# A change to a kernel

A Trainium2 kernel in raw Bass. Each change is traced through the code before it is run; then its result is given, and at the end why.

## The inputs

From the reference program:

~~~python
D_MODEL = 1024
BATCH = 1
SEQ = 128
DEPTH = 1
DEC_BATCH = 1
DEC_SEQ = 128
PAST_LEN = 128
GRID_W = 64
N_HEADS = 8
HEAD_K = D_MODEL // N_HEADS
HEAD_V = D_MODEL // N_HEADS
HGRN_K = N_HEADS * HEAD_K
HGRN_V = N_HEADS * HEAD_V
CHUNK = 16
CONV_DIM = D_MODEL // 2
CONV_WIDTH = 31
N_EXPERTS = 64
N_GROUPS = 8
TOPK_GROUPS = 4
TOP_K = 8
EXPERT_FF = 256
SHARED_FF = 256
ROUTED_SCALE = 2.5
N_MOD = 6
EPS = 1e-6
IN_COLS = 3 * HGRN_K + 2 * HGRN_V + 2 * CONV_DIM + 2 * D_MODEL
kernel_name = 'hybrid_hgrn2_conformer_moe_prefix_diffusion'
_drawn_inputs = setup_inputs
def setup_inputs(seed: int = 0) -> dict:
    key = jax.random.key(seed)
    ks = jax.random.split(key, 32)
    def nrm(k, shape, scale):
        return jax.random.normal(k, shape, jnp.float32) * scale
    d = D_MODEL
    return {
        'x_prompt': nrm(ks[0], (BATCH, SEQ, d), 1.0),
        'x_sample': nrm(ks[1], (DEC_BATCH, DEC_SEQ, d), 1.0),
        'state_hgrn': nrm(ks[2], (DEC_BATCH, DEPTH, 2, N_HEADS, HEAD_K, HEAD_V), 0.3),
        'c': nrm(ks[3], (DEC_BATCH, d), 1.0),
        'c_ctx': nrm(ks[4], (d,), 1.0),
        'w_ada': nrm(ks[5], (DEPTH, d, N_MOD * d), 0.5 * d ** -0.5),
        'b_ada': nrm(ks[6], (DEPTH, N_MOD * d), 0.02),
        'norm1_g': 1.0 + nrm(ks[7], (DEPTH, d), 0.02),
        'w_in': nrm(ks[8], (DEPTH, d, IN_COLS), d ** -0.5),
        'hgrn_lb_logits': nrm(ks[9], (DEPTH, 2, HGRN_K), 0.5),
        'hgrn_norm_g': 1.0 + nrm(ks[10], (DEPTH, HGRN_V), 0.02),
        'w_proj_hgrn': nrm(ks[11], (DEPTH, HGRN_V, d), HGRN_V ** -0.5),
        'conv_dw_w': nrm(ks[12], (DEPTH, CONV_WIDTH, CONV_DIM), CONV_WIDTH ** -0.5),
        'conv_dw_b': nrm(ks[13], (DEPTH, CONV_DIM), 0.02),
        'conv_norm_g': 1.0 + nrm(ks[14], (DEPTH, CONV_DIM), 0.02),
        'conv_norm_b': nrm(ks[15], (DEPTH, CONV_DIM), 0.02),
        'w_proj_conv': nrm(ks[16], (DEPTH, CONV_DIM, d), CONV_DIM ** -0.5),
        'w_out': nrm(ks[17], (DEPTH, d, d), d ** -0.5),
        'norm2_g': 1.0 + nrm(ks[18], (DEPTH, d), 0.02),
        'w_router': nrm(ks[19], (DEPTH, d, N_EXPERTS), d ** -0.5),
        'router_bias': nrm(ks[20], (DEPTH, N_EXPERTS), 0.01),
        'w_expert_gate_up': nrm(ks[21], (DEPTH, N_EXPERTS, d, 2 * EXPERT_FF), d ** -0.5),
        'w_expert_down': nrm(ks[22], (DEPTH, N_EXPERTS, EXPERT_FF, d), EXPERT_FF ** -0.5),
        'w_shared_gate_up': nrm(ks[23], (DEPTH, d, 2 * SHARED_FF), d ** -0.5),
        'w_shared_down': nrm(ks[24], (DEPTH, SHARED_FF, d), SHARED_FF ** -0.5),
        'final_norm_g': 1.0 + nrm(ks[25], (d,), 0.02),
    }
def setup_inputs(seed=0):
    import zlib
    import numpy as np
    out = dict(_drawn_inputs(seed))
    spreads = {}
    factors = {'state_hgrn': 8.0,
     'norm1_g': 2.875,
     'hgrn_norm_g': 6.231,
     'conv_dw_b': 19.177,
     'conv_norm_g': 29.614,
     'conv_norm_b': 37.912,
     'final_norm_g': 7.965,
     'norm2_g': 4.464,
     'router_bias': 3.184}
    for name, (base, spread) in spreads.items():
        noise = np.random.default_rng([zlib.crc32(name.encode()), seed]).standard_normal(out[name].shape)
        drawn = base * np.exp(spread * noise) if base else spread * noise
        out[name] = jnp.asarray(drawn.astype(out[name].dtype))
    for name, factor in factors.items():
        out[name] = (out[name] * factor).astype(out[name].dtype)
    return out
~~~

## The kernel

This version passes the check below. Parts that the changes do not touch are left out, as marked.

~~~python
from contextlib import ExitStack
import concourse.bass as bass
from concourse import mybir
from concourse.alu_op_type import AluOpType as ALU
ACT = mybir.ActivationFunctionType
F32 = mybir.dt.float32
F32R = mybir.dt.float32r
I32 = mybir.dt.int32
U32 = mybir.dt.uint32
AX = mybir.AxisListType.X
P = 128
D = 1024
KD = D // P
NS = 2
T = NS * P
H = 8
NE = 64
FF = 256
TOPK = 8
ROUTED_SCALE = 2.5
# ... lines 21 to 27 left out
FIXED, WIDE, MIDDLE, NARROW = 6, 3, 25, 30
FIRST_FIXED = NE - FIXED
RANKED = NE - FIXED
FIXED_STEPS = FIXED // 2
ONE, TWO, MIX, FOUR = (128,), (64, 64), (64, 32, 32), (32, 32, 32, 32)
STEPS = [TWO] * FIXED_STEPS + [FOUR, TWO, TWO, TWO, FOUR, TWO, TWO, FOUR, ONE, TWO, ONE, FOUR, ONE, TWO, TWO, FOUR, TWO, TWO, FOUR, TWO, TWO, MIX, FOUR]
NSTEPS = len(STEPS)
ITEMS_OF = [len(step) for step in STEPS]
SLOTS_OF = [[(sum(step[:j]), width) for j, width in enumerate(step)] for step in STEPS]
# ... lines 37 to 39 left out
NX = 36
NR = RANKED + NX
# ... lines 42 to 47 left out
NCHUNK = 18
SHARED_STEP, SHARED_DOWN = 18, 20
CHUNK_NO = {}
for n_step, n_items in enumerate(ITEMS_OF):
    if n_step == SHARED_STEP:
        CHUNK_NO["shared gate and up", 0] = len(CHUNK_NO)
        CHUNK_NO["shared gate and up", 1] = len(CHUNK_NO)
    if n_step == SHARED_DOWN:
        CHUNK_NO["shared down"] = len(CHUNK_NO)
    for n_part in range(3):
# ... lines 58 to 65 stand in the diff
assert len(CHUNK_NO) % NCHUNK >= EXTRA_PLACES
C_ID, C_MASK = 0, P
C_TRI = C_MASK + LEVELS * P
C_TRIE = C_TRI + P
C_LT = C_TRIE + NE
C_ECOL = C_LT + 64
C_SUM = C_ECOL + 1
C_KEY = C_SUM + NS
C_KEYCOL = C_KEY + NE
C_ALL = C_KEYCOL + 1
# ... lines 76 to 84 left out
class Own:
    def __init__(self, eng, sem):
        self.eng, self.sem, self.n = eng, sem, 0
    def mark(self, instruction):
        instruction.then_inc(self.sem, 1)
        self.n += 1
        return self.n
    def wait(self, n=None):
        self.eng.wait_ge(self.sem, self.n if n is None else n)
    def step(self, instruction):
        self.mark(instruction)
        self.wait()
def build(nc, A, outs):
    y_prompt, y_sample, new_state = outs
    ctx = ExitStack()
    with ctx:
        def at(name, kb, shape, dt=F32):
            return nc.alloc_sbuf_tensor_at(name, shape, dt, offset=BASE + int(kb * KB))
        def sem(name):
            return ctx.enter_context(nc.semaphore(name))
# ... lines 105 to 129 left out
        consts = at("consts", 189, [P, C_ALL])
# ... lines 131 to 138 left out
        w_r = at("w_r", 181, [P, KD, NE])
        c_pad = at("c_pad", 205, [P, KD, 32])
        mod_cols = at("mod_cols", 205, [NS * KD, 2 * P])
# ... lines 142 to 153 stand in the diff
        act_t = at("act_t", 189.5, [P, 2, P])
        act_r = at("act_r", 190.5, [P, 2 * P])
        sil = at("sil", 191.5, [P, 2 * P])
        y_hi = [at(f"y_hi{i}", 197 + 2 * i, [P, 512], F32R) for i in range(2)]
        y_lo = [at(f"y_lo{i}", 176 + 2 * i, [P, 512], F32R) for i in range(2)]
        pos_i = at("pos_i", 205, [P, NS, NR + 4])
        comb_i = at("comb_i", 206, [P, NS, NR + 4])
# ... lines 161 to 163 left out
        e_row = at("e_row", 196.5, [P, NR + 4], I32)
        act_s = at("act_s", 104, [P, 2, T])
        sil_s = at("sil_s", 185, [P, 2, T])
# ... lines 167 to 175 stand in the diff
        def pb(name):
            return ctx.enter_context(nc.psum_tensor(name, [P, 512], F32))
        bank = [pb(f"bank{i}") for i in range(8)]
        y_acc = [[bank[4 + 2 * s + h] for h in range(2)] for s in range(NS)]
        ident = consts[:, C_ID:C_ID + P]
# ... lines 181 to 200 left out
        nwork = small[0:1, 162:163].bitcast(I32)
# ... lines 202 to 204 left out
        s_chunk = [sem(f"chunk_loaded{i}") for i in range(NCHUNK)]
# ... lines 206 to 214 left out
        proj_ready = sem("proj_ready")
        act_evac, dve_evac = sem("act_evac"), sem("dve_evac")
# ... lines 217 to 233 left out
        s_shift, bcol_ready, bcol_done, brow_ready, brow_done = map(sem, ("shift_rows_loaded", "router_shift_ready", "router_shift_copied", "router_shift_rows_ready", "router_shift_rows_copied"))
        lg_done, inv_rms2_done, diag_inv_done = sem("logits_done"), sem("inverse_rms_done"), sem("inverse_rms_diag_done")
        h_hi_done, t1_ready, t1_evac = sem("h2_hi_done"), sem("x1_by_token_ready"), sem("x1_by_token_copied")
# ... lines 237 to 239 left out
        s_x1_kept, s_x1_back = sem("x1_stored"), sem("x1_loaded")
        g2_ready, g2_evac = sem("gate2_ready"), sem("gate2_evac")
        s_g2_kept, s_g2_back = sem("gate2_stored"), sem("gate2_loaded")
# ... lines 243 to 248 stand in the diff
        gu_done, sil_ready, act_ready = sem("gu_halves_done"), sem("sil_ready"), sem("act_ready")
        t_ready, t_evac = sem("act_t_ready"), sem("act_t_evac")
# ... lines 251 to 254 left out
        w_ada, w_in = A["w_ada"][0], A["w_in"][0]
# ... lines 256 to 271 left out
        number = {name: n for n, (name, _) in enumerate(blocks)}
# ... lines 273 to 283 left out
        def tile_of(name):
            src = blocks[number[name]][1]
# ... lines 286 to 289 left out
        def place_of(number):
            return number % NCHUNK
        def chunk_loaded(eng, step, part, item):
            number = CHUNK_NO[step, part, item]
            eng.wait_ge(s_chunk[place_of(number)], 16 * (number // NCHUNK) + 16)
        def extra_place(b, part, item):
            return 6 * b + 2 * part + item
        def extra_loaded(eng, i, b, part, item):
            eng.wait_ge(s_chunk[extra_place(b, part, item)], i * 16 + 16 * (LOADS_BEFORE_EXTRAS + 1 - NIT))
        def gu_tile(place):
            return chunk[place][:, :].rearrange("p (k f) -> p k f", k=4)
# ... lines 301 to 317 left out
        def fill_bank(name, j=0):
            return bank[fill_no[name, j] % 4]
# ... lines 320 to 327 left out
        def evacuated(eng, name, j=0):
            eng.wait_ge(fills[fill_no[name, j]][2], fills[fill_no[name, j]][3])
        def filled(eng, name, j=0):
            eng.wait_ge(proj_ready, fill_no[name, j] + 1)
# ... lines 332 to 347 left out
        score = r(NS * NE).rearrange("p (s e) -> p s e", s=NS)
# ... lines 349 to 358 left out
        mask = r(NS * NE).rearrange("p (s e) -> p s e", s=NS)
        comb = r(NS * NE).rearrange("p (s e) -> p s e", s=NS)
        wsum = r(2)
        wrec = r(2)
# ... lines 363 to 371 left out
        hot = r(NR)
        hot2 = r(NX)
        hotb = r(NR)
# ... lines 375 to 381 stand in the diff
            n = eng.value_load(nwork, min_val=0, max_val=NX)
            with eng.If(n > 0):
# ... lines 384 to 400 left out
        def _(sp):
            sp.dma_start(x_tok[:, 0, :], A["x_prompt"][0]).then_inc(s_x, 16)
            for x, dst in loads_small[0::2]:
                sp.dma_start(dst, x).then_inc(s_rows, 16)
            sp.dma_start(x_tok[:, 1, :], A["x_sample"][0]).then_inc(s_x, 16)
            for n, (name, src) in enumerate(blocks):
# ... lines 407 to 409 left out
                sp.dma_start(tile_of(name), src).then_inc(s_w[place[name]], 16)
                if name == "ph1":
                    filled(sp, "gb1", 1)
                    sp.dma_start(s0[:, :, :], A["state_hgrn"][0, 0].rearrange("a h k v -> k (a h) v")).then_inc(s_s0, 16)
                if name == "ph1":
                    released(sp, "pc")
                    sp.dma_start(w_r[:, :, :], A["w_router"][0].rearrange("(k p) e -> p k e", p=P)).then_inc(s_wr, 16)
                    sp.dma_start(consts_x[:, :], A["consts_x"]).then_inc(s_cstx, 16)
            def load_part(number, part, e):
                src = dn_src[e] if part == 2 else gu_src[e][:, 4 * part:4 * part + 4, :]
                dst = (dn_tile if part == 2 else gu_tile)(place_of(number))
                sp.dma_start(dst, src).then_inc(s_chunk[place_of(number)], 16)
# ... lines 422 to 424 left out
            sp.dma_start(A["mod_rows"], mod_cols[:, :]).then_inc(s_g2_kept, 16)
            def load_fixed(number):
                step, part, item = CHUNK_AT[number]
                load_part(number, part, FIRST_FIXED + sum(ITEMS_OF[:step]) + item)
            def mod_row(m, s):
                return A["mod_rows"].rearrange("(k s) (m c) -> s m k c", s=NS, m=2)[s:s + 1, m].broadcast_to([P, KD, P])
            for number in range(NCHUNK):
# ... lines 432 to 443 left out
                    sp.wait_ge(merged, 4)
                if number == 13:
# ... lines 446 to 456 stand in the diff
                    return
                if CHUNK_AT[number] == "shared down":
                    sp.wait_ge(shared_done, 1)
                    return
                step, part, item = CHUNK_AT[number]
                if part == 2:
                    sp.wait_ge(dn_done, 2 * step + 2)
                else:
                    sp.wait_ge(gu_done, 2 * step + 1 + part)
            def load_ranked(place, part, e):
                if part == 2:
                    src, dst = dn_src[bass.ds(e, 1)].rearrange("a p c d -> (a p) c d"), dn_tile(place)
                else:
                    src, dst = gu_src[bass.ds(e, 1)][:, :, 4 * part:4 * part + 4, :].rearrange("a p k f -> (a p) k f"), gu_tile(place)
                sp.dma_start(dst, src).then_inc(s_chunk[place], 16)
            sp.wait_ge(order_done, 1)
            for step in range(FIXED_STEPS, NSTEPS):
                if step == SHARED_STEP:
                    for half in range(2):
                        number = CHUNK_NO["shared gate and up", half]
                        freed(number - NCHUNK)
                        sp.dma_start(gu_tile(place_of(number)), cols(A["w_shared_gate_up"][0], 0)[:, 4 * half:4 * half + 4, :]).then_inc(s_chunk[place_of(number)], 16)
                if step == SHARED_DOWN:
                    number = CHUNK_NO["shared down"]
                    freed(number - NCHUNK)
                    sp.dma_start(dn_tile(place_of(number)), A["w_shared_down"][0].rearrange("(c p) d -> p c d", p=P)).then_inc(s_chunk[place_of(number)], 16)
                experts = [sp.value_load(e_row[0:1, j:j + 1], min_val=0, max_val=NE - 1)
                           for j in range(FIRST_ITEM[step], FIRST_ITEM[step] + ITEMS_OF[step])]
# ... lines 485 to 490 stand in the diff
                freed(number)
            sp.wait_ge(s_g2_kept, 16)
            for s in range(NS):
                sp.dma_start(g2row[:, s, :].rearrange("p (k c) -> p k c", k=KD), mod_row(1, s)).then_inc(s_g2_back, 16)
            sp.wait_ge(s_x1_kept, 16)
            sp.dma_start(x1[:, :, :], A["x1"].rearrange("s p d -> p s d")).then_inc(s_x1_back, 16)
            sp.dma_start(fin_g[:, :], A["final_norm_g"].rearrange("(a d) -> a d", a=1).broadcast_to([P, D])).then_inc(s_fing, 16)
            sp.wait_ge(items_done, 2)
# ... lines 499 to 511 left out
            for s, out in enumerate((y_prompt, y_sample)):
                for hf in range(2):
                    c = slice(hf * 512, (hf + 1) * 512)
                    sp.wait_ge(out_done, 2 * s + hf + 1)
                    sp.dma_start(out[0][:, c], fin[:, s, c]).then_inc(s_out, 16)
# ... lines 517 to 519 left out
        def _(pool):
# ... lines 521 to 530 left out
            for half in range(2):
                for d in range(2):
                    for j in range(2):
                        evacuated(pool, f"{('zf', 'zb')[d]}{half}", j)
                        for hh in range(2):
# ... lines 536 to 538 left out
                            nc.gpsimd.tensor_scalar(fg[:, d, c], fg[:, d, c], oml[:, i:i + 1], lb[:, i:i + 1],
                                                    ALU.mult, ALU.add).then_inc(fk_done, 1)
# ... lines 541 to 566 left out
        def _(act):
            own = Own(act, own_act)
            act.dma_start(consts[:, :], A["consts"]).then_inc(s_cst, 16)
# ... lines 570 to 622 left out
            for half in range(2):
                for j in range(2):
                    filled(act, f"q{half}", j)
                    nc.scalar.activation(heads(qk[:, 1, :], half, j), fill_bank(f"q{half}", j)[:, :], ACT.Copy).then_inc(act_evac, 1)
                    split_hi(split.index(f"q{half}") + 1, (2 * j, 2 * j + 1))
                copy_partial(ada_after[f"q{half}"])
                for d, z in enumerate(("zf", "zb")):
                    for j in range(2):
                        filled(act, f"{z}{half}", j)
                        src = fill_bank(f"{z}{half}", j)[:, :]
                        nc.scalar.activation(heads(fg[:, d, :], half, j), src, ACT.Sigmoid)
                        nc.scalar.activation(heads(qk[:, 2 + d, :], half, j), src, ACT.Sigmoid, scale=-1.0).then_inc(act_evac, 1)
# ... lines 635 to 646 left out
            for half in range(2):
                for s in range(NS):
                    filled(act, f"v{half}", s)
                    nc.scalar.activation(v_tok[:, s, half * 512:(half + 1) * 512], fill_bank(f"v{half}", s)[:, :], ACT.Copy).then_inc(act_evac, 1)
# ... lines 651 to 657 left out
            for half in range(2):
                for j in range(2):
# ... lines 660 to 665 left out
                    nc.scalar.activation(tmp[:, n % 2, :], fill_bank(f"og{half}", j)[:, :], ACT.Sigmoid).then_inc(og_sig, 1)
# ... lines 667 to 687 left out
            def o_and_squares(g):
                act.wait_ge(o_ready, g + 1)
                src = bank[4 + g % 2][:, :]
# ... lines 691 to 693 left out
                nc.scalar.activation(tmp[:, g % 2, :], src, ACT.Square).then_inc(o_copied, 1)
            def four_heads(name, dst, j):
                filled(act, name, j)
                nc.scalar.activation(dst[:, 4 * j:4 * j + 4, :].rearrange("p a b -> p (a b)"), fill_bank(name, j)[:, :], ACT.Copy).then_inc(act_evac, 1)
# ... lines 698 to 713 left out
            nc.scalar.activation(b_row[:, :], bank[6][:, 0:NS * NE], ACT.Copy).then_inc(brow_done, 1)
# ... lines 715 to 720 left out
            act.wait_ge(lg_done, 1)
            nc.scalar.activation(score.rearrange("p s e -> p (s e)"), logits, ACT.Sigmoid).then_inc(lg_sig, 1)
# ... lines 723 to 725 left out
            def x1_by_token(j):
                act.wait_ge(t1_ready, j + 1)
                nc.scalar.activation(x1_out[:, j // 2, j % 2 * 512:(j % 2 + 1) * 512], t1_bank(j)[:, :], ACT.Copy).then_inc(t1_evac, 1)
            for j in range(4):
                filled(act, "hr", j)
                s, hf = j // 2, j % 2
# ... lines 732 to 749 stand in the diff
                gathered(0, i * 2 + 3)
                gathered(2, i * 2 + 4)
            def result_hi(b, n):
# ... lines 753 to 755 left out
            for n in range(NSTEPS):
                if n == SHARED_STEP:
# ... lines 758 to 763 stand in the diff
            def extra_pair(b, i, more):
                gate(b, i * 2 + b)
# ... lines 766 to 770 left out
            for s in range(NS):
                act.wait_ge(x2_done, s + 1)
                nc.scalar.activation(fin_sq[:, s, :], fin[:, s, :], ACT.Square, accum_out=ssqf[:, s:s + 1]).then_inc(sqf_done, 1)
        @block.vector
        def _(dve):
# ... lines 776 to 784 left out
            V.tensor_scalar(oml, lb, -1.0, 1.0, ALU.mult, ALU.add).then_inc(vec_copied, 1)
# ... lines 786 to 790 left out
            V.tensor_scalar(ssq, ssq, 1.0 / D, EPS, ALU.mult, ALU.add).then_inc(ssq_ready, 1)
# ... lines 792 to 807 left out
            for j in range(4):
                filled(dve, f"h{j}")
                for kk in range(2):
                    for s in range(NS):
                        k = 2 * j + kk
                        src = fill_bank(f"h{j}")[:, kk * T + s * P:kk * T + (s + 1) * P]
# ... lines 814 to 816 left out
            for j in range(4):
                dve.wait_ge(h1_hi_done, j + 1)
                c = slice(2 * j, 2 * j + 2)
                V.tensor_tensor(h1_lo[:, c, :], h_t[:, c, :], h1_hi[:, c, :].bitcast(F32), ALU.subtract).then_inc(h1_lo_done, 1)
            def split_lo(n, quarters):
                for q in quarters:
                    dve.wait_ge(w_hi_done, 4 * n + q + 1)
                    V.tensor_tensor(part_lo(n, q), tile_of(split[n])[:, :, q * P:(q + 1) * P], part_hi(n, q).bitcast(F32), ALU.subtract).then_inc(w_lo_done, 1)
# ... lines 825 to 837 left out
            for w in range(CW):
                if w in before_tap:
                    split_lo(*before_tap[w])
                for c in range(CC):
                    dst = conv[:, c, :].rearrange("p (s t) -> p s t", s=NS)
                    src = upad[:, c, :, w:w + P]
# ... lines 844 to 855 left out
            def score_tiles(level, groups=range(4)):
                for g in groups:
                    n = 4 * (level + 1) + g
                    dve.wait_ge(sc_ready, n + 1)
                    src = bank[4 + n % 2][:, :].rearrange("p (a t) -> p a t", a=4)
                    dst = att[:, 4 * g:4 * g + 4, :]
                    if level < 0:
                        V.tensor_tensor(dst, src, ident.unsqueeze(1).broadcast_to([P, 4, P]), ALU.mult).then_inc(sc_used, 1)
                    else:
                        V.copy_predicated(dst, mask_of[level].bitcast(U32), src).then_inc(sc_used, 1)
# ... lines 866 to 947 left out
            for g in range(4):
                dve.wait_ge(osq_ready, g + 1)
                V.tensor_scalar(ssq_o[:, 4 * g:4 * g + 4], bank[7][:, 384 + 4 * g:388 + 4 * g], 1.0 / P, EPS, ALU.mult, ALU.add).then_inc(oms_done, 1)
# ... lines 951 to 957 left out
            for j in range(4):
# ... lines 959 to 962 left out
                V.tensor_tensor(dd, dd, gb[:, 2 * j:2 * j + 2, :].rearrange("p h t -> p (h t)"), ALU.add).then_inc(merged, 1)
# ... lines 964 to 987 left out
            for s in range(NS):
                V.tensor_scalar(ms2[:, s:s + 1], bank[4 + s][:, 0:1], 1.0 / D, EPS, ALU.mult, ALU.add).then_inc(ms2_done, 1)
            dve.wait_ge(rms2_done, 1)
            dve.wait_ge(lg_ready, 1)
            dve.wait_ge(brow_done, 1)
            for s in range(NS):
                ins = V.scalar_tensor_tensor(logits[:, s * NE:(s + 1) * NE], bank[6 + s][:, 0:NE], rms2[:, s:s + 1], b_row[:, s * NE:(s + 1) * NE], ALU.mult, ALU.add)
            ins.then_inc(lg_done, 1)
# ... lines 996 to 999 left out
            def one_hots(i):
                widths = STEPS[2 * i] + STEPS[2 * i + 1]
                items, static = len(widths), max(0, min(4, FIXED - 4 * i))
# ... lines 1003 to 1016 left out
                ins.then_inc(built, 1)
            def extra_one_hots(j):
                for s in range(NS):
                    one_hot(sel_p[:, s, :], pos_i[:, s, bass.ds(j, 4)], CX, 4)
                V.tensor_copy(comb_p[:, :, :], comb_i[:, :, bass.ds(j, 4)]).then_inc(built, 1)
            def h_rest(j):
                dve.wait_ge(h_hi_done, j + 1)
                s, hf = j // 2, j % 2
                src = fill_bank("hr", j)[:, :].rearrange("t (p k) -> t p k", k=KD)
                ps = slice(64 * hf, 64 * hf + 64)
                V.scalar_tensor_tensor(h_lo[:, s, :, ps].rearrange("t k p -> t p k"), src, rms2[:, s:s + 1], h_hi[:, s, :, ps].rearrange("t k p -> t p k").bitcast(F32), ALU.mult, ALU.subtract).then_inc(dve_evac, 1)
# ... lines 1028 to 1045 left out
            for s in range(NS):
                own.mark(V.max(best[:, s, :], selm[:, s, :]))
            own.wait()
            for s in range(NS):
# ... lines 1050 to 1076 stand in the diff
            own.step(V.tensor_tensor(size[0:NE, 1:2], size[0:NE, 1:2], size[0:NE, 2:3], ALU.add))
            own.step(V.scalar_tensor_tensor(size[0:NE, 3:4], size[0:NE, 0:1], 64.0, size[0:NE, 1:2], ALU.add, ALU.add))
            own.step(V.tensor_tensor(over[0:NE, :], bank[5][0:NE, 128:129], size[0:NE, 3:4], ALU.subtract))
            for j in range(4):
# ... lines 1081 to 1088 stand in the diff
                dve.wait_ge(pt_ready, p1)
                V.tensor_copy(sel_t[b][:, :], bank[0][:, 0:T])
                for item, (row, width) in enumerate(slots):
# ... lines 1092 to 1102 stand in the diff
            own.step(V.tensor_copy(endx[0:NE, 0:1], bank[5][0:NE, 130:131]))
            own.step(V.tensor_tensor(endx[0:NE, 1:2], endx[0:NE, 0:1], nxt[0:NE, 4:5], ALU.subtract))
            own.mark(V.tensor_scalar(hot[0:NE, RANKED:NR], iota_x, endx[0:NE, 0:1], None, ALU.is_ge))
            own.mark(V.tensor_scalar(hot2[0:NE, :], iota_x, endx[0:NE, 1:2], None, ALU.is_ge))
            own.step(V.tensor_scalar(hotb[0:NE, RANKED:NR], iota_x, endx[0:NE, 1:2], float(CX), ALU.subtract, ALU.mult))
            own.step(V.tensor_tensor(hot[0:NE, RANKED:NR], hot2[0:NE, :], hot[0:NE, RANKED:NR], ALU.subtract))
# ... lines 1109 to 1120 stand in the diff
                V.scalar_tensor_tensor(act_r[:, :], bank[2 + b][:, FF:2 * FF], w_slot[b][:, 0:1], sil[:, :], ALU.mult, ALU.mult).then_inc(act_ready, 1)
            def gathered_next(i, slots):
                gathered(1, i * 2 + 3)
                gathered(3, i * 2 + 4)
                transposed(0, i * 2 + 3, slots)
            def result_lo(b, n):
                for h in range(2):
                    dve.wait_ge(hi_ready, n * 2 + (h + 1))
                    V.tensor_tensor(y_lo[h][:, :], bank[(3 - b, 2 + b)[h]][:, :], y_hi[h][:, :].bitcast(F32), ALU.subtract).then_inc(y_ready, 1)
# ... lines 1130 to 1140 left out
            for n in range(NSTEPS):
# ... lines 1142 to 1144 left out
                    dve.wait_ge(sg_done, 1)
                    V.tensor_tensor(act_s[:, :, :].rearrange("p c t -> p (c t)"), sil_s[:, :, :].rearrange("p c t -> p (c t)"), bank[0][:, :], ALU.mult).then_inc(act_s_done, 1)
                gate(b, n)
# ... lines 1148 to 1153 stand in the diff
                    else:
# ... lines 1155 to 1161 stand in the diff
                gate(b, i * 2 + b)
                if b:
                    with dve.If(more):
                        gathered_next(i, EXTRA_SLOTS)
                else:
                    transposed(1, i * 2 + 2, EXTRA_SLOTS)
                    extra_one_hots(i * 4 + (RANKED - 4 * NIT + 4))
# ... lines 1169 to 1177 left out
            def residual(s):
                own.wait()
                dve.wait_ge(s_x1_back, 16)
                V.tensor_tensor(fin[:, s, :], fin[:, s, :], x1[:, s, :], ALU.add).then_inc(x2_done, 1)
            def mean_square(s):
                dve.wait_ge(sqf_done, s + 1)
                V.tensor_scalar(ssqf[:, s:s + 1], ssqf[:, s:s + 1], 1.0 / D, EPS, ALU.mult, ALU.add).then_inc(f_ssq, 1)
            def final_norm(s):
                dve.wait_ge(f_rms, s + 1)
                dve.wait_ge(s_fing, 16)
                for hf in range(2):
                    c = slice(hf * 512, (hf + 1) * 512)
                    V.scalar_tensor_tensor(fin[:, s, c], fin[:, s, c], rmsf[:, s:s + 1], fin_g[:, c], ALU.mult, ALU.mult).then_inc(out_done, 1)
# ... lines 1191 to 1199 left out
        def _(pe):
# ... lines 1201 to 1418 left out
            project("ph0", o_t, before_k=lambda k: pe.wait_ge(ob_used, k // 2 + 1))
# ... lines 1420 to 1438 left out
            def router(k):
                if k % 2 == 0:
                    pe.wait_ge(g_done, k // 2 + 1)
                for s in range(NS):
                    ins = mm(bank[6 + s][:, 0:NE], h_t[:, k, s * P:(s + 1) * P], w_r[:, k, :], start=(k == 0), stop=(k == KD - 1))
                return ins
            def gained_to_tokens(j):
                s, hf = j // 2, j % 2
                b = open_fill("hr", j)
                for i in range(4):
                    mm(b[:, i * P:(i + 1) * P], h_t[:, 4 * hf + i, s * P:(s + 1) * P], ident, start=(i == 0), stop=False)
            def add_shift(j):
                s, hf = j // 2, j % 2
                pe.wait_ge(diag_inv_done, s + 1)
# ... lines 1453 to 1462 stand in the diff
            sum_squares(0)
# ... lines 1464 to 1479 stand in the diff
                pe.wait_ge(pt_evac, n + 1)
                for half in range(2):
                    number = CHUNK_NO["shared gate and up", half]
                    pe.wait_ge(s_chunk[place_of(number)], 16 * (number // NCHUNK) + 16)
                for col0, out, done in ((0, bank[1], sg_ready), (FF, bank[0], su_ready)):
                    for c in range(2):
                        col = col0 + c * P
                        for k in range(KD):
# ... lines 1488 to 1498 stand in the diff
                    nc.tensor.transpose(bank[0][:, s * P:(s + 1) * P], sel_p[:, s, b * P:(b + 1) * P].bitcast(F32), ident)
                items = weights.shape[2]
                for s in range(NS):
                    ins = mm(bank[0][:, T:T + items], sel_p[:, s, b * P:(b + 1) * P].bitcast(F32), weights[:, s, :], start=(s == 0), stop=(s == 1))
                ins.then_inc(pt_ready, 1)
            def weights_of(n):
                if n < FIXED_STEPS:
                    return comb[:, :, FIRST_FIXED + 2 * n:FIRST_FIXED + 2 * n + 2]
                return comb_i[:, :, FIRST_ITEM[n]:FIRST_ITEM[n] + ITEMS_OF[n]]
# ... lines 1508 to 1513 left out
            tri = consts[:, C_TRI:C_TRI + P]
            pe.wait_ge(lg_mask, 1)
            mm(bank[5][:, 0:NE], tri, mask[:, 0, :], start=True, stop=True)
            mm(bank[5][:, NE:2 * NE], tri, mask[:, 1, :], start=True, stop=False)
            mm(bank[5][:, NE:2 * NE], ones[:, :], mask[:, 0, :], start=False, stop=True)
            for s in range(NS):
                mm(bank[5][0:NE, 128:129], mask[:, s, :], ones[:, 0:1], start=(s == 0), stop=(s == 1))
# ... lines 1521 to 1543 stand in the diff
                ins.then_inc(pt1_ready, 1)
                pe.wait_ge(diag2_done, 2)
                pe.wait_ge(order_done, 1)
                mm(bank[7][:, 0:T], ones[:, :], diag2[:, :], start=True, stop=True).then_inc(spread2, 1)
            def item_tables():
                pe.wait_ge(oh_done, 1)
                pe.wait_ge(pt1_copied, 1)
                for s in range(NS):
                    out = bank[6][:, s * NR:(s + 1) * NR]
                    mm(out, tmp[0:NE, 0, s * P:(s + 1) * P], hot[0:NE, :], start=True, stop=False)
                    mm(out, neg[0:NE, :], hotb[0:NE, :], start=False, stop=True)
                    mm(bank[6][:, (2 + s) * NR:(3 + s) * NR], tmp[0:NE, 0, T + s * P:T + (s + 1) * P], hot[0:NE, :], start=True, stop=True)
                mm(bank[6][0:1, 4 * NR:4 * NR + NX], consts[0:NE, C_ECOL:C_ECOL + 1], hot[0:NE, RANKED:NR], start=True, stop=True)
                mm(bank[6][0:1, 5 * NR:5 * NR + 1], nxt[0:NE, 4:5], ones[0:NE, 0:1], start=True, stop=True).then_inc(items_ready, 1)
            def shared_down():
                number = CHUNK_NO["shared down"]
                pe.wait_ge(act_s_done, 1)
                pe.wait_ge(s_chunk[place_of(number)], 16 * (number // NCHUNK) + 16)
# ... lines 1562 to 1567 left out
            def gather_next(i, weights):
                pe.wait_ge(built, i + 2)
# ... lines 1570 to 1572 left out
                gather(0)
                pe.wait_ge(gbk_evac, i * 2 + 2)
                gather(1)
                pe.wait_ge(ga_evac, i * 2 + 3)
                gather(2)
                pe.wait_ge(gbk_evac, i * 2 + 3)
# ... lines 1579 to 1600 stand in the diff
                for half in range(2):
                    for item in range(2):
                        extra_loaded(pe, i, b, half, item)
                    gate_up_half(b, EXTRA_SLOTS, half, [gu_tile(extra_place(b, half, item)) for item in range(2)])
# ... lines 1605 to 1635 left out
            for n in range(NSTEPS):
# ... lines 1637 to 1642 left out
                if n == 1:
                    pe.wait_ge(items_done, 2)
# ... lines 1645 to 1703 left out
def kernel(**inputs):
# ... lines 1705 to 1709 left out
    for name in INPUTS:
        array = np.ascontiguousarray(inputs[name])
        arrays[f"in_{name}"] = array
        aps[name] = nc.dram_tensor(f"in_{name}", array.shape, mybir.dt.from_np(array.dtype), kind="ExternalInput").ap()
    arrays["in_consts"] = constants()
    aps["consts"] = nc.dram_tensor("in_consts", (P, C_ALL), F32, kind="ExternalInput").ap()
    arrays["in_consts_x"] = routing_constants()
    aps["consts_x"] = nc.dram_tensor("in_consts_x", (P, X_ALL), F32, kind="ExternalInput").ap()
    aps["mod_rows"] = nc.dram_tensor("mod_rows_kept", (NS * KD, 2 * P), F32, kind="Internal").ap()
    aps["x1"] = nc.dram_tensor("x1_kept", (NS, P, D), F32, kind="Internal").ap()
# ... lines 1720 to 1724 left out
~~~

## The check

Each version is built for the chip and then run in the instruction-level simulator with its race detector on. The run must end, and the outputs must be finite and agree with the reference within bounds. A version can fail by a data race, a semaphore race, a deadlock, NaN or inf, wrong values, a read of memory that it has not written, or a refusal by the build. The simulator fills memory that was never written with NaN and refuses most reads of bytes that still belong to an earlier tile. The race detector takes semaphore waits and drains, with what follows from them, as order. Queue order serves between TensorE's matmuls and transposes, except in the row-tile case below; on another engine it does not order a compute instruction's write after an earlier compute instruction's read, whatever the distance. It also counts as data races, when nothing orders them, two engines on one PSUM bank and 32-partition quadrant, reads included; two matmuls from different row tiles of one tiling mode into one bank and quadrant; and two Pool instructions in which different Q7 cores both read or both write the same 16 partitions, the cores being counted from each operand's start partition. A wait on an engine's compute instruction covers its earlier compute instructions. Most reads of SBUF or PSUM bytes last written under another tensor's name are refused, padding included.

## Change 1, to the kernel above

~~~diff
--- before.py
+++ after.py
@@ -58,8 +58,9 @@
         for n_item in range(n_items):
             CHUNK_NO[n_step, n_part, n_item] = len(CHUNK_NO)
 CHUNK_AT = {number: key for key, number in CHUNK_NO.items()}
-PLACES = [152, 160, 168, 112, 120, 80, 88, 0, 8, 144, 16, 24, 72, 32, 40, 48, 56, 64]
+PLACES = [152, 160, 168, 112, 120, 80, 88, 0, 8, 144, 16, 24, 72, 32, 40, 48, 56, 96]
 EXTRA_PLACES = 12
+FIXED_LATE = 16
 FINAL_PLACES = (15, 16, 17)
 LOADS_BEFORE_EXTRAS = (len(CHUNK_NO) - EXTRA_PLACES) // NCHUNK + 1
 assert len(RANK_OF) == RANKED and len(CHUNK_NO) == 3 * NE + 3 and len(PLACES) == NCHUNK
@@ -142,12 +143,12 @@
         b_router = at("b_router", 207, [P, NE])
         mod = at("mod", 207.25, [P, 48, NS])
         chunk = [at(f"chunk{i}", PLACES[i], [P, 2048]) for i in range(NCHUNK)]
-        x1_out = at("x1_out", 64, [P, NS, D])
+        x1_out = at("x1_out", 56, [P, NS, D])
         shift_row = at("shift_row", 128, [P, NS, D])
         b_row = at("b_row", 192.5, [P, NS * NE])
         h_lo = at("h_lo", 128, [P, NS, KD, P], F32R)
         h_hi = at("h_hi", 136, [P, NS, KD, P], F32R)
-        xg = at("xg", 96, [P, KD, 2 * P])
+        xg = at("xg", 64, [P, KD, 2 * P])
         sel_p = at("sel_p", 182, [P, NS, 2 * P], F32R)
         consts_x = at("consts_x", 184, [P, X_ALL])
         sel_t = [at(f"sel_t{i}", 187 + i, [P, T], F32R) for i in range(2)]
@@ -167,9 +168,9 @@
         diag_inv = at("diag_inv", 176, [P, T])
         diag2 = at("diag2", 177, [P, T])
         inv2 = at("inv2", 180, [P, T])
-        fin = at("fin", 96, [P, NS, D])
+        fin = at("fin", 64, [P, NS, D])
         fin_sq = at("fin_sq", 112, [P, NS, D])
-        g2row = at("g2row", 64, [P, NS, D])
+        g2row = at("g2row", 96, [P, NS, D])
         fin_g = at("fin_g", 48, [P, D])
         x1 = at("x1", 56, [P, NS, D])
         rt = at("rt", 197, [P, 2048])
@@ -243,6 +244,7 @@
         cnt_ready, nx_done, end_ready, oh_done = map(sem, ("count_ready", "nx_done", "end_ready", "onehot_done"))
         pt1_ready, pt1_copied = sem("post_ready"), sem("post_copied")
         hot_done, order_ready, order_done = sem("ranked_onehot_done"), sem("expert_order_ready"), sem("expert_order_done")
+        weights_done = sem("fixed_weights_done")
         items_ready, items_done = sem("items_ready"), sem("items_done")
         built, ga_ready, ga_evac, gbk_ready, gbk_evac = map(sem, ("built", "gather_a", "gather_a_evac", "gather_b", "gather_b_evac"))
         pt_ready, pt_evac = sem("sel_t_ready"), sem("sel_t_evac")
@@ -375,7 +377,9 @@
         neg = r(P)
         assert off[0] <= 2048
         def t1_bank(j):
-            return bank[(4, 6, 7, 4)[j]]
+            return bank[1 + 2 * (j % 2)]
+        first_gather_bank = (bank[4], bank[6], bank[7], bank[0])
+        assert [fill_bank("hr", j) for j in range(4)] == bank[0:4]
         iota_x = consts_x[0:NE, X_IOTA:X_IOTA + NX]
         def extras(eng, first, pair):
             eng.wait_ge(items_done, 2)
@@ -446,11 +450,8 @@
                     released(sp, "wo0")
                 if number == 15:
                     released(sp, "wo1")
-                if number == 17:
-                    sp.wait_ge(t1_evac, 4)
-                    sp.dma_start(A["x1"].rearrange("s p d -> p s d"), x1_out[:, :, :]).then_inc(s_x1_kept, 16)
-                    sp.wait_ge(s_x1_kept, 16)
-                load_fixed(number)
+                if number < FIXED_LATE:
+                    load_fixed(number)
             def freed(number):
                 if CHUNK_AT[number][0] == "shared gate and up":
                     sp.wait_ge(su_ready, 1)
@@ -485,6 +486,11 @@
                 for part in range(3):
                     for item, e in enumerate(experts):
                         number = CHUNK_NO[step, part, item]
+                        if number == NCHUNK + 4:
+                            sp.wait_ge(t1_ready, 4)
+                            load_fixed(17)
+                            sp.wait_ge(s_x1_kept, 16)
+                            load_fixed(16)
                         freed(number - NCHUNK)
                         load_ranked(place_of(number), part, e)
             for number in (max(n for n in CHUNK_AT if place_of(n) == at_) for at_ in FINAL_PLACES):
@@ -732,18 +738,21 @@
                 src = fill_bank("hr", j)[:, :].rearrange("t (p k) -> t p k", k=KD)
                 ps = slice(64 * hf, 64 * hf + 64)
                 nc.scalar.activation(h_hi[:, s, :, ps].rearrange("t k p -> t p k"), src, ACT.Copy, scale=rms2[:, s:s + 1]).then_inc(h_hi_done, 1)
-            for j in range(4):
-                x1_by_token(j)
             def gathered(part, n, src=bank[0]):
                 act.wait_ge(ga_ready, n)
                 nc.scalar.activation(xg[:, 2 * part:2 * part + 2, :].rearrange("p k n -> p (k n)"), src[:, :], ACT.Copy).then_inc(ga_evac, 1)
-            gathered(0, 1)
-            gathered(2, 2, bank[2])
+            gathered(0, 1, first_gather_bank[0])
+            gathered(2, 2, first_gather_bank[2])
+            x1_by_token(0)
+            x1_by_token(1)
             act.wait_ge(spread2, 1)
             nc.scalar.activation(inv2[:, :], bank[7][:, 0:T], ACT.Copy).then_inc(inv2_done, 1)
             def gate(b, n):
                 act.wait_ge(gu_done, n * 2 + 2)
                 nc.scalar.activation(sil[:, :], bank[2 + b][:, 0:FF], ACT.Silu).then_inc(sil_ready, 1)
+                if isinstance(n, int) and n == 0:
+                    x1_by_token(2)
+                    x1_by_token(3)
                 act.wait_ge(t_ready, n + 1)
                 nc.scalar.activation(act_t[:, :, :].rearrange("p c n -> p (c n)"), bank[2 + b][:, 0:2 * P], ACT.Copy).then_inc(t_evac, 1)
             def gathered_next(i):
@@ -758,6 +767,9 @@
                     act.wait_ge(sg_ready, 1)
                     nc.scalar.activation(sil_s[:, :, :].rearrange("p c t -> p (c t)"), bank[1][:, :], ACT.Silu).then_inc(sg_done, 1)
                 gate(n % 2, n)
+                if n == 0:
+                    act.wait_ge(t1_evac, 4)
+                    act.dma_start(A["x1"].rearrange("s p d -> p s d"), x1_out[:, :, :]).then_inc(s_x1_kept, 16)
                 if n % 2 and n + 1 < NSTEPS:
                     gathered_next(n // 2)
                 result_hi(n % 2, n)
@@ -1050,27 +1062,35 @@
                 own.mark(V.match_replace(rep[:, s, :], best[:, s, :], selm[:, s, :], BIG))
             own.wait()
             V.tensor_tensor(mask, rep, selm, ALU.not_equal).then_inc(lg_mask, 1)
-            filled(dve, "hr", 3)
+            filled(dve, "hr", 0)
             h_rest(0)
-            h_rest(1)
             dve.wait_ge(lg_mask, 1)
             dve.wait_ge(cnt_ready, 1)
             own.step(V.scalar_tensor_tensor(posm, bank[5][:, 0:NS * NE].rearrange("p (s e) -> p s e", s=NS), 1.0, mask, ALU.add, ALU.mult))
             own.step(V.tensor_scalar(pos_f[:, :, :], posm[:, :, FIRST_FIXED:NE], 1.0, None, ALU.subtract))
             dve.wait_ge(s_cstx, 16)
             one_hots(0)
-            h_rest(2)
-            h_rest(3)
-            own.step(V.tensor_tensor(comb, score, mask, ALU.mult))
-            own.step(V.tensor_reduce(wsum, comb, AX, ALU.add))
-            own.step(V.reciprocal(wrec, wsum))
-            for s in range(NS):
-                own.mark(V.tensor_scalar(comb[:, s, :], comb[:, s, :], wrec[:, s:s + 1], ROUTED_SCALE, ALU.mult, ALU.mult))
+            for j in (1, 2, 3):
+                filled(dve, "hr", j)
+                h_rest(j)
+            def gathered(part, n, src=bank[1]):
+                dve.wait_ge(gbk_ready, n)
+                V.tensor_copy(xg[:, 2 * part:2 * part + 2, :].rearrange("p k n -> p (k n)"), src[:, :]).then_inc(gbk_evac, 1)
+            gathered(1, 1, first_gather_bank[1])
+            gathered(3, 2, first_gather_bank[3])
             own.mark(V.scalar_tensor_tensor(key_row[0:NE, :], bank[5][0:NE, 192:192 + NE], 64.0, consts[0:NE, C_KEY:C_KEY + NE], ALU.mult, ALU.add))
             own.step(V.scalar_tensor_tensor(key_col[0:NE, :], bank[5][0:NE, 128:129], 64.0, consts[0:NE, C_KEYCOL:C_KEYCOL + 1], ALU.mult, ALU.add))
             own.step(V.tensor_scalar(above[0:NE, :], key_row[0:NE, :], key_col[0:NE, 0:1], None, ALU.is_gt))
             own.step(V.tensor_reduce(rank_e[0:NE, :], above[0:NE, :], AX, ALU.add))
             V.tensor_scalar(hot[0:NE, 0:RANKED], consts_x[0:NE, X_RANK:X_RANK + RANKED], rank_e[0:NE, 0:1], None, ALU.is_equal).then_inc(hot_done, 1)
+            own.step(V.tensor_tensor(comb, score, mask, ALU.mult))
+            own.step(V.tensor_reduce(wsum, comb, AX, ALU.add))
+            own.step(V.reciprocal(wrec, wsum))
+            for s in range(NS):
+                ins = V.tensor_scalar(comb[:, s, :], comb[:, s, :], wrec[:, s:s + 1], ROUTED_SCALE, ALU.mult, ALU.mult)
+            ins.then_inc(weights_done, 1)
+            dve.wait_ge(order_ready, 1)
+            V.tensor_copy(e_row[0:1, 0:RANKED], bank[5][0:1, 320:320 + RANKED]).then_inc(order_done, 1)
             own.mark(V.tensor_scalar(size[0:NE, 0:1], rank_e[0:NE, :], float(WIDE), 64.0, ALU.is_lt, ALU.mult))
             own.mark(V.tensor_scalar(size[0:NE, 1:2], rank_e[0:NE, :], float(RANKED), 32.0, ALU.is_ge, ALU.mult))
             own.step(V.tensor_scalar(size[0:NE, 2:3], rank_e[0:NE, :], float(WIDE + MIDDLE), -32.0, ALU.is_ge, ALU.mult))
@@ -1081,8 +1101,6 @@
                 own.mark(V.tensor_scalar(nxt[0:NE, j:j + 1], over[0:NE, :], CX * float(j), None, ALU.is_gt))
             own.wait()
             V.tensor_reduce(nxt[0:NE, 4:5], nxt[0:NE, 0:4], AX, ALU.add).then_inc(nx_done, 1)
-            dve.wait_ge(order_ready, 1)
-            V.tensor_copy(e_row[0:1, 0:RANKED], bank[7][0:1, 320:320 + RANKED]).then_inc(order_done, 1)
             for s in range(NS):
                 V.tensor_scalar(diag2[:, s * P:(s + 1) * P], ident, rms2[:, s:s + 1], None, ALU.mult).then_inc(diag2_done, 1)
             def transposed(b, p1, slots):
@@ -1092,11 +1110,6 @@
                     rows_i = slice(row, row + width)
                     ins = V.tensor_copy(w_slot[b][rows_i, :], bank[0][rows_i, T + item:T + item + 1])
                 ins.then_inc(pt_evac, 1)
-            def gathered(part, n, src=bank[1]):
-                dve.wait_ge(gbk_ready, n)
-                V.tensor_copy(xg[:, 2 * part:2 * part + 2, :].rearrange("p k n -> p (k n)"), src[:, :]).then_inc(gbk_evac, 1)
-            gathered(1, 1)
-            gathered(3, 2, bank[3])
             transposed(0, 1, SLOTS_OF[0])
             dve.wait_ge(nx_done, 1)
             dve.wait_ge(end_ready, 1)
@@ -1109,12 +1122,13 @@
             V.scalar_tensor_tensor(hotb[0:NE, RANKED:NR], hotb[0:NE, RANKED:NR], size[0:NE, 3:4], hot[0:NE, RANKED:NR], ALU.add, ALU.mult).then_inc(oh_done, 1)
             dve.wait_ge(pt1_ready, 1)
             V.tensor_copy(tmp[0:NE, 0, :], bank[6][0:NE, :]).then_inc(pt1_copied, 1)
-            dve.wait_ge(items_ready, 1)
-            own.mark(V.tensor_copy(e_row[0:1, RANKED:NR], bank[6][0:1, 4 * NR:4 * NR + NX]))
-            own.mark(V.tensor_copy(nwork, bank[6][0:1, 5 * NR:5 * NR + 1]))
-            for s in range(NS):
-                own.mark(V.tensor_scalar(pos_i[:, s, 0:NR], bank[6][:, s * NR:(s + 1) * NR], 1.0, None, ALU.subtract))
-                V.tensor_copy(comb_i[:, s, 0:NR], bank[6][:, (2 + s) * NR:(3 + s) * NR]).then_inc(items_done, 1)
+            def items():
+                dve.wait_ge(items_ready, 1)
+                own.mark(V.tensor_copy(e_row[0:1, RANKED:NR], bank[6][0:1, 4 * NR:4 * NR + NX]))
+                own.mark(V.tensor_copy(nwork, bank[6][0:1, 5 * NR:5 * NR + 1]))
+                for s in range(NS):
+                    own.mark(V.tensor_scalar(pos_i[:, s, 0:NR], bank[6][:, s * NR:(s + 1) * NR], 1.0, None, ALU.subtract))
+                    V.tensor_copy(comb_i[:, s, 0:NR], bank[6][:, (2 + s) * NR:(3 + s) * NR]).then_inc(items_done, 1)
             def gate(b, n):
                 dve.wait_ge(sil_ready, n + 1)
                 dve.wait_ge(pt_evac, n + 1)
@@ -1148,6 +1162,8 @@
                 if b == 0:
                     transposed(1, n + 2, SLOTS_OF[n + 1])
                     if n == 0:
+                        result_lo(b, n)
+                        items()
                         dve.wait_ge(items_done, 2)
                     if i + 1 < NIT:
                         one_hots(i + 1)
@@ -1155,7 +1171,8 @@
                         extra_one_hots(RANKED)
                 elif i + 1 < NIT:
                     gathered_next(i, SLOTS_OF[n + 1])
-                result_lo(b, n)
+                if n:
+                    result_lo(b, n)
                 if 2 <= n < 6:
                     shared_input(n - 2)
             def extra_pair(b, i, more):
@@ -1453,10 +1470,8 @@
                 mm(fill_bank("hr", j)[:, :], diag_inv[:, s * P:(s + 1) * P], shift_row[:, s, hf * 512:(hf + 1) * 512], start=False, stop=True).then_inc(proj_ready, 1)
             def x1_to_tokens(j):
                 s, hf = j // 2, j % 2
-                if j == 0:
-                    pe.wait_ge(lg_done, 1)
-                if j == 3:
-                    pe.wait_ge(t1_evac, 1)
+                if j >= 2:
+                    pe.wait_ge(t1_evac, j - 1)
                 for i in range(4):
                     ins = nc.tensor.transpose(t1_bank(j)[:, i * P:(i + 1) * P], x_t[:, 4 * hf + i, s * P:(s + 1) * P], ident)
                 ins.then_inc(t1_ready, 1)
@@ -1464,16 +1479,18 @@
             project("wo1", ga)
             sum_squares(1)
             sum_squares(2)
+            pe.wait_ge(brow_done, 1)
+            for k in range(4):
+                router(k)
             sum_squares(3)
-            pe.wait_ge(brow_done, 1)
-            for k in range(KD):
+            for k in range(4, KD):
                 ins = router(k)
             ins.then_inc(lg_ready, 1)
             for j in range(4):
                 gained_to_tokens(j)
             pe.wait_ge(s_shift, 32)
-            for j in range(4):
-                add_shift(j)
+            add_shift(0)
+            add_shift(1)
             def shared_up(n):
                 pe.wait_ge(h2_done, 4)
                 pe.wait_ge(gbk_evac, n)
@@ -1488,11 +1505,11 @@
                             w = gu_tile(place_of(CHUNK_NO["shared gate and up", k // 4]))
                             ins = mm(out[:, c * T:(c + 1) * T], w[:, k % 4, col:col + P], h_t[:, k, :], start=(k == 0), stop=(k == KD - 1))
                     ins.then_inc(done, 1)
-            def gather(part, banks=2):
+            def gather(part):
                 for c in range(2):
                     k = 2 * part + c
                     for n, (s, src) in enumerate(((0, h_hi), (0, h_lo), (1, h_hi), (1, h_lo))):
-                        ins = mm(bank[part % banks][:, c * 2 * P:(c + 1) * 2 * P], src[:, s, k, :], sel_p[:, s, :], start=(n == 0), stop=(n == 3))
+                        ins = mm(bank[part % 2][:, c * 2 * P:(c + 1) * 2 * P], src[:, s, k, :], sel_p[:, s, :], start=(n == 0), stop=(n == 3))
                 ins.then_inc(gbk_ready if part % 2 else ga_ready, 1)
             def turn(b, weights):
                 for s in range(NS):
@@ -1521,23 +1538,32 @@
             for s in range(NS):
                 ins = mm(bank[5][0:NE, 192:192 + NE], ones[:, 0:NE], mask[:, s, :], start=(s == 0), stop=(s == 1))
             ins.then_inc(cnt_ready, 1)
+            add_shift(2)
+            add_shift(3)
+            def first_gather(n, s, src):
+                for part in range(4):
+                    for c in range(2):
+                        ins = mm(first_gather_bank[part][:, c * 2 * P:(c + 1) * 2 * P], src[:, s, 2 * part + c, :], sel_p[:, s, :], start=(n == 0 and c == 0), stop=(n == 3))
+                    if n == 3:
+                        ins.then_inc(gbk_ready if part % 2 else ga_ready, 1)
+            pe.wait_ge(built, 1)
+            pe.wait_ge(lg_done, 1)
+            pe.wait_ge(h_hi_done, 2)
+            first_gather(0, 0, h_hi)
+            pe.wait_ge(h_hi_done, 4)
+            first_gather(1, 1, h_hi)
+            evacuated(pe, "hr", 1)
+            first_gather(2, 0, h_lo)
+            evacuated(pe, "hr", 3)
+            first_gather(3, 1, h_lo)
             x1_to_tokens(0)
             x1_to_tokens(1)
-            x1_to_tokens(2)
-            x1_to_tokens(3)
-            pe.wait_ge(built, 1)
-            evacuated(pe, "hr", 3)
-            for part in range(4):
-                gather(part, 4)
-            pe.wait_ge(hot_done, 1)
-            pe.wait_ge(t1_evac, 3)
-            mm(bank[7][0:1, 320:320 + RANKED], consts[0:NE, C_ECOL:C_ECOL + 1], hot[0:NE, 0:RANKED], start=True, stop=True).then_inc(order_ready, 1)
-            pe.wait_ge(ga_evac, 1)
-            turn(0, weights_of(0))
+            def expert_order():
+                pe.wait_ge(hot_done, 1)
+                mm(bank[5][0:1, 320:320 + RANKED], consts[0:NE, C_ECOL:C_ECOL + 1], hot[0:NE, 0:RANKED], start=True, stop=True).then_inc(order_ready, 1)
             def before_tables():
                 pe.wait_ge(nx_done, 1)
                 mm(bank[5][0:NE, 130:131], consts[0:NE, C_TRIE:C_TRIE + NE], nxt[0:NE, 4:5], start=True, stop=True).then_inc(end_ready, 1)
-                pe.wait_ge(t1_evac, 4)
                 for s in range(NS):
                     nc.tensor.transpose(bank[6][0:NE, s * P:(s + 1) * P], posm[:, s, :], ident)
                     ins = nc.tensor.transpose(bank[6][0:NE, T + s * P:T + (s + 1) * P], comb[:, s, :], ident)
@@ -1579,22 +1605,33 @@
                 gather(3)
                 pe.wait_ge(ga_evac, i * 2 + 4)
                 turn(0, weights)
-            def gate_up_half(b, slots, half, tiles):
+            def gate_up_half(b, slots, half, tiles, before_k=None):
                 for k in range(4 * half, 4 * half + 4):
+                    if before_k is not None:
+                        before_k(k)
                     for (row, width), w in zip(slots, tiles):
                         c = b * P + row
                         ins = mm(bank[2 + b][row:row + width, :], xg[:, k, c:c + width], w[:, k % 4, :], start=(k == 0), stop=(k == KD - 1))
                 ins.then_inc(gu_done, 1)
             def gate_up(n):
                 i, b = divmod(n, 2)
-                pe.wait_ge(ga_evac, i * 2 + 2)
-                pe.wait_ge(gbk_evac, i * 2 + 2)
                 for half in range(2):
+                    pe.wait_ge(ga_evac, i * 2 + 1 + half)
+                    pe.wait_ge(gbk_evac, i * 2 + 1 + half)
                     for item in range(ITEMS_OF[n]):
                         chunk_loaded(pe, n, half, item)
-                    gate_up_half(b, SLOTS_OF[n], half, [gu_tile(place_of(CHUNK_NO[n, half, item])) for item in range(ITEMS_OF[n])])
-                    if n == 0:
-                        (item_tables if half else before_tables)()
+                    gate_up_half(b, SLOTS_OF[n], half, [gu_tile(place_of(CHUNK_NO[n, half, item])) for item in range(ITEMS_OF[n])],
+                                 before_k=(lambda k: expert_order() if k == 2 else None) if n == 0 else None)
+                    if (n, half) == (0, 0):
+                        pe.wait_ge(weights_done, 1)
+                        pe.wait_ge(gbk_evac, 2)
+                        turn(0, weights_of(0))
+                        before_tables()
+                    if (n, half) == (0, 1):
+                        x1_to_tokens(2)
+                        x1_to_tokens(3)
+                    if (n, half) == (1, 0):
+                        item_tables()
             def extra_gate_up(b, i):
                 pe.wait_ge(ga_evac, i * 2 + 2)
                 pe.wait_ge(gbk_evac, i * 2 + 2)
~~~

### Trace

**Step 1. The diff, hunk by hunk.**
- `PLACES[17]` goes from 64 to 96; `FIXED_LATE = 16` is new.
- `x1_out` 64→56, `xg` 96→64, `fin` 96→64, `g2row` 64→96. `shift_row` and `h_lo` stay at 128, `h_hi` at 136.
- New semaphore `weights_done`.
- `t1_bank` becomes banks 1, 3, 1, 3; `first_gather_bank` is 4, 6, 7, 0; hr fills are asserted to be banks 0 to 3.
- SP: chunks 16 and 17 load late, at number 22; the `x1` store leaves SP.
- ACT: first gathers precede `x1_by_token(0)` and `(1)`; 2 and 3 move into `gate(0)`; ACT issues the store.
- DVE: `filled(dve, "hr", 3)` becomes `filled(dve, "hr", 0)`, with one wait per later j; combine weights, `order_done` and `items()` move.
- PE: half the router before `sum_squares(3)`, `add_shift(2)` and `(3)` after `cnt_ready`, interleaved `first_gather`, `expert_order` inside `gate_up(0)`, `item_tables` in `gate_up(1)`.

**Step 2. Space.**
`x1_out`, 2·1024·4 = 8 KiB, is 56–64, the bytes of chunk 16. `xg`, 8·256·4 = 8 KiB, is 64–72, no longer a chunk. Chunk 17 is 96–104 and `act_s` starts at 104. Besides `x1_out` on chunk 16, these regions do not overlap one another.

**Step 3. Late loads: can SP hang or overwrite?**
Step 3 is FOUR, numbers 18 to 29, so 22 is its part 1 item 0. Numbers 18 to 21 wait on `gu_done` 1, 1, 2, 2. SP then waits `t1_ready` 4. PE issues `x1_to_tokens(2)` and `(3)` after half 1 of step 0, waiting `t1_evac` 1 and 2, which ACT gives before its `spread2` wait. `s_x1_kept` comes from ACT after `gate(0, 0)`. Chunks 16 and 17 are first needed by the down part of step 2. No cycle shows. Chunk 16 overwrites `x1_out` only after `sp.wait_ge(s_x1_kept, 16)`, and the store itself follows `act.wait_ge(t1_evac, 4)`. What stood at 96 before chunk 17 is in left-out lines.

**Step 4. First gather's flags.**
`start=(n == 0 and c == 0)`. As the Trainium skill's PSUM page says, the start clears the written bits of the whole bank in the quadrants written. For c = 1, n = 0 the matmul has no start, finds clear bits in columns 256:512 and overwrites. Passes n = 1 to 3 then add in both halves. Each part has its own bank, so interleaving parts clears nothing foreign. The sums are right.

**Step 5. First gather's banks.**
Banks 4, 6 and 7 were read by DVE for `ms2` and `logits`; `pe.wait_ge(lg_done, 1)` follows both. Bank 0 held hr 0: ACT's read is covered by `h_hi_done` 2, DVE's by `built` 1, since `one_hots(0)` comes after `h_rest(0)`. Banks 1 and 3 for the x1 transposes are covered by `evacuated(pe, "hr", 1)` and `evacuated(pe, "hr", 3)`. These close.

**Step 6. Bank 5 with `expert_order`.**
It writes columns 320:378. DVE reads of `posm`, `key_row` and `key_col` precede `hot_done`. The later read of column 128 comes after DVE's own `order_ready` wait, and PE's next write there waits `nx_done`. The start clears bits, not data, so column 128 survives.

**Step 7. What did `filled(dve, "hr", 3)` protect?**
The removed wait stood before every `h_rest`. Those write `h_lo`:
`h_lo = at("h_lo", 128, [P, NS, KD, P], F32R)`.
At the same offset stands `shift_row = at("shift_row", 128, [P, NS, D])`. Both occupy 128–136 KiB. The reader of `shift_row` is PE, in `add_shift(j)`: `mm(fill_bank("hr", j)[:, :], diag_inv[...], shift_row[:, s, hf * 512:(hf + 1) * 512], ...)`.

Question: can `h_rest(0)` write bytes that a later `add_shift` still reads?
- j = 0: s = 0, hf = 0, so `ps = slice(0, 64)`. The write covers `h_lo[:, 0, k, 0:64]` for all eight k, elements k·128 to k·128+63. For k = 4 these are 512 to 575.
- `add_shift(1)`: s = 0, hf = 1, reads `shift_row` elements 512 to 1023 of the same s, on the same partitions. Byte offsets 2048 to 2303 past 128 KiB are in both.

The write is not confined to the part that `add_shift(0)` has consumed, because the stride runs through every k.

**Step 8. Is there any order between them?**
`add_shift(1)` signals only through its `then_inc(proj_ready, 1)`, reaching `fill_no["hr", 1] + 1`. DVE before `h_rest(0)` waits `filled(dve, "hr", 0)`, one lower. Inside, `dve.wait_ge(h_hi_done, 1)` leads to ACT, which for j = 0 did `filled(act, "hr", 0)`. `lg_mask` is DVE's own. `lg_ready` was incremented before the gained transposes. `dve.wait_ge(cnt_ready, 1)`, which would follow `add_shift(1)` on PE, comes after `h_rest(0)`. No chain reaches the second read, so a DVE write and a PE read of the same SBUF bytes are unordered.

**Step 9. The other trips.**
`h_rest(1)` writes s = 0 after `filled` 1, when both s = 0 reads are complete: ordered. `h_rest(2)` waits hr 2 and `h_hi_done` 3, writing `h_lo[:, 1, k, 0:64]`, while `add_shift(3)` reads elements 512 to 1023 of s = 1 with only hr 3 to announce it. The same fault occurs again. `h_rest(3)` is ordered. `h_hi` at 136–144 touches no `shift_row` byte.

**Step 10. Would another failure come first?**
By timing, `add_shift(1)` directly follows `add_shift(0)`, while DVE still has the top-8 and mask work before `h_rest(0)`, so the value read is probably the right one and no foreign-tensor read need occur. For j = 3, the ACT copy of hr 2 and its signal stand before the DVE write, giving PE time as well. Absence of order is enough for the detector.

**Step 11. Remaining places.**
`gate_up(0)` half 1 needs `ga_evac` 2 and `gbk_evac` 2, both given before DVE's routing chain. `x1_by_token(3)` reads bank 3 before ACT's `t_evac` 1, on which the down product needs `act_t`; the exact wait on PE is left out. `item_tables` uses bank 6; `pe.wait_ge(items_done, 2)` at n == 1 stands in printed code, with its neighbours left out. `brow_done` is waited earlier than before; its producer is ACT's copy into `b_row`. DVE calls `result_lo(0, 0)` before `items()`, as nothing in the step 0 result depends on the tables in the printed lines.

**Step 12. Weighing.**
The late loads, the bank swaps and the interleaved accumulation hold in the printed lines. The weakened wait does not: `h_lo` and `shift_row` share 128–136 KiB, and two pairs of accesses are left without order on every schedule. The forecast is a data race in SBUF, first between `add_shift(1)`'s read and `h_rest(0)`'s write, then between `add_shift(3)` and `h_rest(2)`.

Verdict before the run: it fails with a data race (chance of passing: 4 in 100).

### Result

The version failed with a data race.

~~~text
RaceCondition: Single-core race (core 0)
WRITE(h_lo_114) without proper synchronization with prior op READ(shift_row_112) which is PE instruction #1953, but this WRITE is only synchronized with PE instructions through #1952.
Prior Instruction I-6487 :  PE Matmult wait:S[inverse_rms_diag_done]>=1 out=[dt.float32@bank1_set:[[512, 128], [1, 512]]] in=[dt.float32@shift_row_112_set+512:[[2048, 128], [1, 512]], dt.float32@diag_inv_137_set:[[256, 128], [1, 128]]] start_tensor_calc=False stop_tensor_calc=True tile_size=(128, 128) tile_position=(0, 0)  update:S[proj_ready]++1
Current Instruction I-3577 : DVE TensorScalarPtr wait:S[h2_hi_done]>=1 out=[dt.float32r@h_lo_114_set:[[2048, 128], [1, 64], [128, 8]]] in=[dt.float32@bank0_set:[[512, 128], [1, 512]], dt.float32@small_81_set+154:[[256, 128], [1, 1]], dt.float32@h_hi_115_set:[[2048, 128], [1, 64], [128, 8]]] op0=AluOpType.mult reverse0=False op1=AluOpType.subtract reverse1=False apply_transpose=False is_tensor_scalar_addr=False is_scalar_tensor_tensor=True is_tensor_tensor_scan=False negate_second_output=False  update:S[dve_evac]++1
~~~

## Trying a fix

Steps 7 to 9 found this: PE #1953 is `add_shift(1)`, reading `shift_row` from element 512; the DVE write is `h_rest(0)`, covered only through #1952, `add_shift(0)`. Each half-pair needs its odd `filled`. Separately, `before_tables` rewrites bank 7 without `ga_evac` 2.

~~~diff
--- before.py
+++ after.py
@@ -1063,5 +1063,5 @@
             own.wait()
             V.tensor_tensor(mask, rep, selm, ALU.not_equal).then_inc(lg_mask, 1)
-            filled(dve, "hr", 0)
+            filled(dve, "hr", 1)
             h_rest(0)
             dve.wait_ge(lg_mask, 1)
@@ -1072,5 +1072,5 @@
             one_hots(0)
             for j in (1, 2, 3):
-                filled(dve, "hr", j)
+                filled(dve, "hr", j | 1)
                 h_rest(j)
             def gathered(part, n, src=bank[1]):
@@ -1625,4 +1625,5 @@
                     if (n, half) == (0, 0):
                         pe.wait_ge(weights_done, 1)
+                        pe.wait_ge(ga_evac, 2)
                         pe.wait_ge(gbk_evac, 2)
                         turn(0, weights_of(0))
~~~

`j | 1` gives 1, 3, 3, so both reads of each `shift_row` half precede its first `h_lo` write. PE issues `add_shift(3)` without needing a later DVE step, so no cycle arises. The added `ga_evac` wait orders ACT's read of bank 7 before the `spread2` matmul; ACT gives it from `ga_ready` 2 alone. Left-out PE order around `gate_up(1)` and bank 3, and earlier users of the moved bytes, remain the risk. Chance of passing: 77 in 100.

The patched version stopped with an error in the simulator.

~~~text
RuntimeError: I-6531: start=False matmul into bank4 outside an open accumulation group in that PSUM bank (none started, already stopped, or the data belongs to another group): missing start=True?
~~~

### A second try, on top of the first

The first fault is gone: the message is no longer the `h_lo` race, and another fault that it hid now shows. Bank 4 is `first_gather_bank[0]`, which takes two column halves in each pass. `start=(n == 0 and c == 0)` opens one group for the bank, but `stop=(n == 3)` already closes it in the last pass at c = 0. The matmul for c = 1 then comes with `start=False` after the stop. Counting from I-6487, add_shift(1), over the printed PE matmuls and waits, the number likely falls there. Pass 0 cannot be blamed: `gained_to_tokens` likewise starts only its first column block, and its later ones run. A second start would clear the first half's written bits, so the stop must move to c = 1, in all four parts.

~~~diff
--- before.py
+++ after.py
@@ -1544,5 +1544,5 @@
                 for part in range(4):
                     for c in range(2):
-                        ins = mm(first_gather_bank[part][:, c * 2 * P:(c + 1) * 2 * P], src[:, s, 2 * part + c, :], sel_p[:, s, :], start=(n == 0 and c == 0), stop=(n == 3))
+                        ins = mm(first_gather_bank[part][:, c * 2 * P:(c + 1) * 2 * P], src[:, s, 2 * part + c, :], sel_p[:, s, :], start=(n == 0 and c == 0), stop=(n == 3 and c == 1))
                     if n == 3:
                         ins.then_inc(gbk_ready if part % 2 else ga_ready, 1)
~~~

Each of banks 4, 6, 7 and 0 now has one start, on its first matmul, and one stop, on its eighth, which also carries the ready signal. All reads follow that signal, so no open group is read. Sums and waits are unchanged. The run has not yet gone past the first gather, so the moved regions, late loads and left-out order around bank 3 are still untested. Chance of passing: 77 in 100.

The patched version passed the check.

The pass confirms the odd fill waits together with `stop` on each bank's last matmul; the patched version was not run on a chip. The patch cures the race. `h_rest(0)` and `h_rest(2)` give up overlap with `add_shift(1)` and `add_shift(3)`. The `ga_evac` 2 wait was not tested alone; it also holds `turn(0)`, though only the bank 7 write needs it. That the refused matmul was the one for `c == 1` in pass 3 was counted partly over left-out lines; the pass bears it out, since the second try took away only the `stop` just before it in each bank.

## Why change 1 failed

The deciding rule: a semaphore wait orders only up to the increment it names (message), and a write to bytes that another engine reads needs such an order with that read. Before the change, `filled(dve, "hr", 3)` stood ahead of all four `h_rest` calls and covered every read of `shift_row`. On a chip the engines synchronize only through semaphores, and the Trainium skill's architecture page calls unsynced access a real hazard. Harm depends on timing and was not run.

The second fault has its own rule, from the simulator: in this kernel, a matmul without `start` needs an open group in its bank on the quadrants it writes, and the first `stop` on those quadrants closes the group there for every column of the bank, not for one column range. It is a rule of the check: the Trainium skill's PSUM page reports that setting the last-matmul flag has no observable effect on hardware, so the moved `stop` only quiets the check and changes no sum.

The trace in hindsight. Steps 7 and 8 decided the first fault, and the message names exactly their pair. Step 9's second pair was not shown by a run; the patched version orders it too.

Step 12 is false on two points. "The bank swaps ... hold in the printed lines": `gathered(2, 2, first_gather_bank[2])` has ACT reading bank 7. By the end of half 0 of step 0 the only count of `ga_evac` that PE had waited for was 1; `gbk_evac` 2, `hot_done` and `weights_done` come from DVE. `before_tables` then writes `bank[7][:, 0:T]` after `nx_done`, `diag2_done` and `order_done`, all from DVE, so no printed wait covers that ACT read. Step 11's "both given before DVE's routing chain" is false as an order for `ga_evac` 2: ACT gives it, and no printed wait puts it before that chain. No run reported this race, so it is likely, not shown.

"The interleaved accumulation" did not hold for the check either: step 4 judged `start` and the sums, but not `stop`, and the first try's run refused the flags. The pass settles them only with the moved `stop`.

The pass also settles the doubts on the late loads and `x1_out` for the simulator. Steps 3 and 11 left points to unseen lines.

To carry over. When one late wait is split into a wait per piece, check the strided footprint of each write against every remaining read of the tensor that shares its bytes; when a reader moves to a new PSUM bank, find the wait that covers it before that bank's next write; when one bank holds several column ranges in one group, set the stop on the bank's last matmul alone.
